# A change to a kernel

A Trainium2 kernel in Tile. Each change is traced through the code before it is run; then its result is given, and at the end why.

## The inputs

From the reference program:

~~~python
D_MODEL = 1024
BATCH = 1
SEQ = 512
DEPTH = 1
N_ATTN_HEADS = 8
HEAD_DIM = 64
D_ATTN = N_ATTN_HEADS * HEAD_DIM
MOBA_BLOCK = 256
MOBA_TOPK = 3
MOBA_QUERY_CHUNK = 32
SSM_GROUP = 16
D_SSM = D_MODEL - D_ATTN
N_SSM_GROUPS = D_SSM // SSM_GROUP
SSM_STATE = 64
DT_MIN = 1e-3
DT_MAX = 1e-1
D_MIX = D_ATTN + D_SSM
D_IN = 3 * D_ATTN + D_SSM
D_FF = 256 * ((8 * D_MODEL // 3 + 255) // 256)
RMS_EPS = 1e-6
NEG_INF = -1e30
kernel_name = 'hymba_moba_s5_macaron_layer'
_first_inputs = setup_inputs
_narrow_inputs = setup_inputs
~~~

The reference program's inputs, by name, type and shape:

~~~text
x: float32 [1, 512, 1024]
ffn1_pre_g: float32 [1, 1024]
ffn1_w_gate: float32 [1, 1024, 2816]
ffn1_w_up: float32 [1, 1024, 2816]
ffn1_w_down: float32 [1, 2816, 1024]
ffn1_post_g: float32 [1, 1024]
mix_pre_g: float32 [1, 1024]
w_in: float32 [1, 1024, 2048]
lam_re: float32 [1, 32, 64]
lam_im: float32 [1, 32, 64]
log_dt: float32 [1, 32]
b_re: float32 [1, 32, 64, 16]
b_im: float32 [1, 32, 64, 16]
c_re: float32 [1, 32, 16, 64]
c_im: float32 [1, 32, 16, 64]
d_skip: float32 [1, 32, 16]
w_glu: float32 [1, 512, 512]
b_glu: float32 [1, 512]
attn_out_g: float32 [1, 512]
ssm_out_g: float32 [1, 512]
w_out: float32 [1, 1024, 1024]
mix_post_g: float32 [1, 1024]
ffn2_pre_g: float32 [1, 1024]
ffn2_w_gate: float32 [1, 1024, 2816]
ffn2_w_up: float32 [1, 1024, 2816]
ffn2_w_down: float32 [1, 2816, 1024]
ffn2_post_g: float32 [1, 1024]
~~~

## The kernel

This version passes the check below. Parts that the changes do not touch are left out, as marked.

~~~python
import math
from contextlib import ExitStack
import numpy as np
import concourse.bass as bass
import concourse.tile as tile
from concourse import mybir
F32 = mybir.dt.float32
F32R = mybir.dt.float32r
AF = mybir.ActivationFunctionType
OP = mybir.AluOpType
AX = mybir.AxisListType
PSUM = bass.MemoryType.PSUM
P = 128
S = 512
D = 1024
F = 2816
NF = F // P
NK = D // P
EPS = 1e-6
H = 256
class Core:
    def __init__(self, tc, ctx):
        self.tc = tc
        self.nc = nc = tc.nc
        self.ctx = ctx
        self.const = ctx.enter_context(tc.tile_pool(name="const", bufs=1))
        self.ps = ctx.enter_context(tc.tile_pool(name="ps", bufs=8, space=PSUM))
        self.wk = ctx.enter_context(tc.tile_pool(name="wk", bufs=1))
        self.wp = ctx.enter_context(tc.tile_pool(name="wp", bufs=4))
        self.ident = self.const.tile([P, P], F32, name="ident")
        self.h = [self.const.tile([P, D], F32, name=f"h{t}") for t in range(4)]
        self.xh = self.const.tile([P, NK, S], F32R, name="xh")
        self.xl = self.const.tile([P, NK, S], F32R, name="xl")
        self.mhalf = self.const.tile([P, 1], F32, name="mhalf")
        nc.vector.memset(self.mhalf, -0.5)
        self.n = 0
    def bank(self, name):
        self.n += 1
        return self.ps.tile([P, 512], F32, tag="ps", name=f"{name}_{self.n}")
    def small(self, name, w=1):
        self.n += 1
        return self.wk.tile([P, w], F32, tag=f"sm{w}", bufs=16 if w == 1 else 8, name=f"{name}_{self.n}")
    def rsqrt(self, ss, add):
        v, rs = self.small("v"), self.small("rs")
        if ss.shape[1] == 2:
            self.nc.vector.scalar_tensor_tensor(v, ss[:, 0:1], add, ss[:, 1:2], op0=OP.add, op1=OP.add)
        else:
            self.nc.vector.tensor_reduce(v, ss, AX.X, OP.add)
            self.nc.vector.tensor_scalar(v, v, add, None, op0=OP.add)
        self.nc.gpsimd.tensor_tensor(rs, v, self.mhalf, OP.pow)
        return rs
    def t512(self, name):
        self.n += 1
        return self.wk.tile([P, 512], F32, tag="t512", bufs=6, name=f"{name}_{self.n}")
    def gain(self, row, scale=None):
        nc = self.nc
        self.n += 1
        g = self.wk.tile([P, D], F32, tag="g", bufs=2, name=f"g_{self.n}")
        self.tc.keep_in_program_order(nc.sync.dma_start(g, row.partition_broadcast(P)))
        if scale is not None:
            nc.vector.tensor_scalar(g, g, scale, None, op0=OP.mult)
        return g
    def load(self, src, w=1024):
        self.n += 1
        raw = self.wp.tile([P, 1024], F32, tag="w0", bufs=3, name=f"w0_{self.n}")[:, :w]
        self.nc.sync.dma_start(raw, src)
        return raw
    def weight(self, src, w=1024, raw=None, pool=None, eng=None):
        nc = self.nc
        if raw is None:
            raw = self.load(src, w)
        self.n += 1
        hi, lo = ((pool or self.wp).tile([P, 1024], F32R, tag=f"w{i}", name=f"w{i}_{self.n}")[:, :w] for i in (1, 2))
        nc.scalar.activation(hi, raw, AF.Copy)
        (eng or nc.vector).tensor_tensor(lo, raw, hi.bitcast(F32), OP.subtract)
        return hi, lo
    def pre_norm(self, t, g, on_dve=False):
        nc = self.nc
        ss = self.small("ss", 2)
        xn = [self.t512("xn") for _ in range(2)]
        with self.tc.high_priority(PRIO):
            for q in range(2):
                src = self.h[t][:, 512 * q:512 * q + 512]
                if on_dve:
                    nc.vector.tensor_tensor_reduce(xn[q], src, src, 1.0, 0.0, OP.mult, OP.add, ss[:, q:q + 1])
                else:
                    nc.scalar.activation(xn[q], src, AF.Square, accum_out=ss[:, q:q + 1])
            rs = self.rsqrt(ss, D * EPS)
            for q in range(2):
                c = slice(512 * q, 512 * q + 512)
                nc.vector.scalar_tensor_tensor(xn[q], self.h[t][:, c], rs, g[q] if isinstance(g, list) else g[:, c],
                                               op0=OP.mult, op1=OP.mult)
        def transposes():
            with self.tc.high_priority(PRIO):
                for q in range(2):
                    self.turn(t, q, xn[q])
        return transposes
    def turn(self, t, q, xn):
        nc = self.nc
        pt = self.bank("tp")
        for j in range(4):
            nc.tensor.transpose(pt[:, j * P:(j + 1) * P], xn[:, j * P:(j + 1) * P], self.ident)
        p3 = pt.rearrange("p (k c) -> p k c", k=4)
        hi, lo = (x[:, 4 * q:4 * q + 4, t * P:(t + 1) * P] for x in (self.xh, self.xl))
        nc.scalar.activation(hi, p3, AF.Copy)
        nc.vector.tensor_tensor(lo, p3, hi.bitcast(F32), OP.subtract)
    def mm3(self, out, ah, al, bh, bl, first, last):
        nc = self.nc
        nc.tensor.matmul(out, ah, bh, start=first, stop=False)
        nc.tensor.matmul(out, ah, bl, start=False, stop=False)
        nc.tensor.matmul(out, al, bh, start=False, stop=last)
    def proj_T(self, units, out, cols, ks=range(NK)):
        hi, lo = units
        c0, c1 = cols
        for k in ks:
            self.mm3(out[:, c0:c1], hi[:, k * P:(k + 1) * P], lo[:, k * P:(k + 1) * P],
                     self.xh[:, k, c0:c1], self.xl[:, k, c0:c1], k == 0, k == NK - 1)
    def halves(self, units, hooks):
        for half in range(2):
            for i, (u, pb) in enumerate(units):
                self.proj_T(u, pb, (half * H, half * H + H))
                if half == 0:
                    for f in hooks.get(i, ()):
                        f()
    def open_ffn(self, ctx, tab):
        def pool(name, c, bufs=1):
            self.n += 1
            return c.enter_context(self.tc.tile_pool(name=f"{name}_{self.n}", bufs=bufs, reuse_waits="tile"))
        self.hid = pool("hida", ctx)
        below, low, self.top = ExitStack(), ExitStack(), ExitStack()
        self.xsum = pool("xsum", below)
        self.filler = None
        if tab is not None:
            self.filler = tab.steps(pool("tab", self.top), self.nc.vector)
        def drain():
            for _ in self.filler or ():
                pass
            self.filler = None
            self.top.close()
            self.top = ExitStack()
        def first():
            drain()
            self.late = pool("hidb", low).tile([P, NF - HALF_F, S], F32, name=f"late_{self.n}")
            self.sum = pool("sum", self.top)
        def second():
            drain()
            p = pool("split", self.top, 3)
            if tab is not None:
                self.filler = tab.rest(pool("rest", self.top), self.xsum, self.nc.vector)
            return p
        def third():
            drain()
            low.close()
            below.close()
            return pool("last", self.top, LAST)
        self.open_first, self.open_second, self.open_third = first, second, third
    def ring(self, tag, n, dt):
        base = 3 if tag == "w0" else 4
        i = self.turns[tag] = self.turns.get(tag, -1) + 1
        self.n += 1
        own = i % (base + n) < base
        return (self.wp if own else self.sum).tile([P, 1024], dt, tag=tag, bufs=base if own else n, name=f"{tag}_{self.n}")
    def parts(self, src):
        nc = self.nc
        hi, lo = self.ring("w1", 1, F32R), self.ring("w2", 1, F32R)
        nc.scalar.activation(hi, src, AF.Copy)
        nc.vector.tensor_tensor(lo, src, hi.bitcast(F32), OP.subtract)
        return hi, lo
    def input_sums(self):
        nc = self.nc
        v = nc.vector
        self.n += 1
        tt = [self.xsum.tile([P, 2, 4, H], F32R, tag=f"t{i}", name=f"t{i}_{self.n}") for i in (1, 2, 4)]
        tt = [(t[:, 0], t[:, 1]) for t in tt]
        def at(x, a, b, r):
            return x[:, 4 * a + 2 * r:4 * a + 2 * r + 2, H * b:H * b + H]
        def whole(a, b, r):
            f = self.t512("b").rearrange("p (k c) -> p k c", k=2)
            v.tensor_tensor(f, at(self.xh, a, b, r).bitcast(F32), at(self.xl, a, b, r).bitcast(F32), OP.add)
            return f
        def sub(f, g, hi, lo):
            v.tensor_tensor(f, f, g, OP.subtract)
            nc.scalar.activation(hi, f, AF.Copy)
            v.tensor_tensor(lo, f, hi.bitcast(F32), OP.subtract)
        for r in range(2):
            t1, t2, t4 = ([x[:, 2 * r:2 * r + 2] for x in t] for t in tt)
            b11, b12 = whole(0, 0, r), whole(0, 1, r)
            sub(b12, b11, *t1)
            b22 = whole(1, 1, r)
            sub(b22, b12, *t2)
            b21 = whole(1, 0, r)
            sub(b21, b22, *t4)
        def third():
            for r in range(2):
                b22, b12 = whole(1, 1, r), whole(0, 1, r)
                sub(b22, b12, at(self.xh, 0, 1, r), at(self.xl, 0, 1, r))
        x = (self.xh, self.xl)
        return third, {1: (*x, 0, 0), 2: (*x, 4, 0), 3: (*x, 4, H), 7: (*x, 0, H),
                       5: (*tt[0], 0, 0), 6: (*tt[1], 0, 0), 4: (*tt[2], 0, 0)}
    def weight_sums(self, raws, spare):
        nc = self.nc
        v = nc.vector
        p, r = slice(0, 512), slice(512, 1024)
        w = [{} for _ in raws]
        for d, (ra, rb) in zip(w, raws):
            a = self.parts(ra)
            d[1], d[2] = (*a, 0), (*a, 4)
        for d, (ra, rb), s1 in zip(w, raws, spare):
            self.n += 1
            x = [self.sum.tile([P, 512], F32R, tag=f"s1{j}", bufs=2, name=f"s1{j}_{self.n}") for j in "hl"]
            v.tensor_tensor(s1, rb[:, p], rb[:, r], OP.add)
            nc.scalar.activation(x[0], s1, AF.Copy)
            v.tensor_tensor(x[1], s1, x[0].bitcast(F32), OP.subtract)
            d[5] = (*x, 0)
        for d, (ra, rb), s1 in zip(w, raws, spare):
            v.tensor_tensor(rb[:, p], ra[:, p], rb[:, p], OP.subtract)
            v.tensor_tensor(ra[:, p], s1, ra[:, p], OP.subtract)
            v.tensor_tensor(ra[:, r], ra[:, r], ra[:, p], OP.subtract)
            c = self.parts(ra)
            d[6], d[3] = (*c, 0), (*c, 4)
        for d, (ra, rb) in zip(w, raws):
            b = self.parts(rb)
            d[7], d[4] = (*b, 0), (*b, 4)
        return w
    def pairs(self, wgu, f0, hidden, sums, done):
        nc = self.nc
        v = nc.vector
        self.turns = {}
        lo, hi = slice(0, H), slice(H, 512)
        banks = [[self.bank(n) for n in ("c11", "c21", "c12", "p5")] for m in range(2)]
        for m in range(2):
            for i in (1, 2):
                nc.tensor.matmul(banks[m][i][:, lo], self.xh[:, 0, :P], self.xh[:, 0, lo], start=True, stop=True)
        third, x = sums
        for fa in range(f0, NF, 2):
# ... lines 236 to 243 left out
            def product(m, i, out, first, last):
                ah, al, ka = w[m][i]
                bh, bl, kb, c = x[i]
                for k in range(4):
                    s = slice((ka + k) * P, (ka + k + 1) * P)
                    t = slice(c, c + H)
                    for n, (l, r) in enumerate(((ah, bh), (ah, bl), (al, bh))):
                        nc.tensor.matmul(out, l[:, s], r[:, kb + k, t], start=first and k == 0 and n == 0,
                                         stop=last and k == 3 and n == 2, skip_group_check=True)
            p5, c22 = [None, None], [None, None]
            for i in (1, 5, 6, 2, 7, 3, 4):
                for m in range(2):
                    c11, c21, c12, tmp = (b[:, lo] for b in banks[m])
                    product(m, i, {1: c11, 2: c11, 5: tmp, 3: c12}.get(i, c21), i in (1, 5), i in (5, 2, 3, 4))
                    with self.tc.high_priority(PRIO):
                        if i == 1:
                            nc.scalar.activation(c21, c11, AF.Copy)
                        elif i == 5:
                            p5[m] = self.t512("p5")[:, lo]
                            nc.scalar.activation(p5[m], tmp, AF.Copy)
                        elif i == 6:
                            v.tensor_tensor(c12, c21, p5[m], OP.add)
                        elif i == 7:
                            c22[m] = self.t512("c22")[:, lo]
                            v.tensor_tensor(c22[m], c21, p5[m], OP.add)
                if i in (2, 7, 3, 4):
                    f, h = {2: (0, 0), 7: (1, 1), 3: (0, 1), 4: (1, 0)}[i]
                    src = c22 if i == 7 else [banks[m][{2: 0, 3: 2, 4: 1}[i]][:, lo] for m in range(2)]
                    done(fa + f, h, *src)
    def ffn(self, wgu, wd, gains, tail, hooks, first, direct, store=None):
        nc = self.nc
        hidden, gpost, pools, sums = [], [], [], []
        def evac(f, pg, pu):
            sg = self.t512("sg")
            h = self.hid.tile([P, S], F32, name=f"h{f}_{self.n}", tag=f"h{f}")
            nc.scalar.activation(sg, pg, AF.Silu)
            nc.vector.tensor_tensor(h, sg, pu, OP.mult)
            hidden.append(h)
            if f == 3:
                gpost.extend(gains())
            for _ in range(STEPS.get(f, 0)):
                next(self.filler or iter(()), None)
            if f == max(1, direct - 3):
                sums.append(self.input_sums())
            if f == direct - 2:
                self.open_first()
        NS = 2
        us = [(u, self.bank("gu")) for u in first]
        self.halves(us, hooks)
        for f in range(NS):
            evac(f, us[2 * f][1], us[2 * f + 1][1])
        for f in range(NS, direct):
            ug, uu = self.weight(wgu[f, 0]), self.weight(wgu[f, 1])
            pg, pu = self.bank("pg"), self.bank("pu")
            self.proj_T(ug, pg, (0, S))
            self.proj_T(uu, pu, (0, S))
            evac(f, pg, pu)
        hidden.extend(self.hid.tile([P, S], F32, name=f"h{f}_{self.n}", tag=f"h{f}") for f in range(direct, HALF_F))
        hidden.extend(self.late[:, f] for f in range(NF - HALF_F))
        def done(f, half, pg, pu):
            sg = self.t512("sg")[:, :H]
            c = slice(half * H, half * H + H)
            nc.scalar.activation(sg, pg, AF.Silu)
            nc.vector.tensor_tensor(hidden[f][:, c], sg, pu, OP.mult)
        self.pairs(wgu, direct, hidden, sums[0], done)
        pools.append(self.open_second())
        def split(k, pool, bufs):
            hi, lo = (pool.tile([P, S], F32R, tag=f"s{j}", bufs=bufs, name=f"s{j}_{self.n}") for j in "hl")
            nc.scalar.activation(hi, hidden[k], AF.Copy)
            nc.vector.tensor_tensor(lo, hidden[k], hi.bitcast(F32), OP.subtract)
            return hi, lo
        def mm(t, d, k, a, w):
            c = slice(d * 512, (d + 1) * 512)
            self.mm3(acc[t][d], a[0][:, t * P:(t + 1) * P], a[1][:, t * P:(t + 1) * P], w[0][:, c], w[1][:, c],
                     k == order[0], k == order[-1])
        order = [*range(HALF_F, NF), *range(HALF_F)]
        acc = [[self.bank("d") for d in range(2)] for t in range(4)]
        held = []
        for i, k in enumerate(order):
            if i == NF - HALF_F:
                pools.append(self.open_third())
            last = i >= NF - LAST
            a = split(k, pools[-1], 3 if len(pools) == 1 else LAST + 2)
# ... lines 327 to 353 left out
        left = []
# ... lines 355 to 363 left out
LAST = 5
DIRECT1 = 8
STEPS = {1: 1, 2: 1, 3: 2, 4: 2, 5: 4}
DIRECT2 = 4
PRIO = 400
HALF_F = 11
def lay_gate_up(wg, wu):
    def one(w):
        return w.reshape(NK, P, NF, P).transpose(2, 1, 0, 3).reshape(NF, P, NK * P)
    return np.ascontiguousarray(np.stack([one(wg), one(wu)], axis=1))
DRAM = bass.MemoryType.DRAM
E32 = float(np.float32(math.e))
EDEL = math.log(math.e) - math.log(E32)
MAGIC = 12582912.0
# ... lines 378 to 380 left out
PIF = 3.1415925
def cmul(eng, ore, oim, ar, ai, br, bi, t1, t2):
    eng.tensor_tensor(t1, ar, br, OP.mult)
    eng.tensor_tensor(t2, ai, bi, OP.mult)
    eng.tensor_tensor(ore, t1, t2, OP.subtract)
    eng.tensor_tensor(t1, ar, bi, OP.mult)
    eng.tensor_tensor(t2, ai, br, OP.mult)
    eng.tensor_tensor(oim, t1, t2, OP.add)
class Tables:
    def __init__(self, core, ctx, lam, bpad, bturn, cpad, dcol, i32):
        self.core, self.nc = core, core.nc
        self.lam, self.bpad, self.bturn, self.cpad, self.dcol, self.i32 = lam, bpad, bturn, cpad, dcol, i32
        dp = ctx.enter_context(core.tc.tile_pool(name="tabdram", bufs=1, space=DRAM))
        self.si = [dp.tile([4, P, 512], F32, name=f"si{j}") for j in range(2)]
        self.ca = [dp.tile([4, P, 512], F32, name=f"ca{j}") for j in range(2)]
        self.e = [dp.tile([4, P, 512], F32, name=f"e{j}") for j in range(2)]
        self.m = dp.tile([4, P, 224], F32, name="m")
        self.w = dp.tile([2, 4, 16 * P], F32, name="win")
        self.sm = core.const.tile([P, 16, 24], F32, name="ssm_small")
        self.ns = 0
    def s16(self):
        self.ns += 1
        return self.sm[:, :, self.ns - 1]
    def powe(self, x):
        nc = self.nc
        y, c = self.s16(), self.tmp
        nc.gpsimd.tensor_tensor(y, self.ebase, x, OP.pow)
        nc.vector.tensor_scalar(c, x, EDEL, 1.0, op0=OP.mult, op1=OP.add)
        nc.vector.tensor_tensor(y, y, c, OP.mult)
        return y
    def scalars(self, pool):
        nc = self.nc
        v = nc.vector
        self.tmp, self.ebase = self.s16(), self.s16()
        v.memset(self.ebase, E32)
        pk = pool.tile([P, 48], F32, name="lam")
        self.core.tc.keep_in_program_order(nc.sync.dma_start(pk, self.lam))
        lr, li, ldt = pk[:, 0:16], pk[:, 16:32], pk[:, 32:48]
        dt = self.powe(ldt)
# ... lines 420 to 426 left out
        v.tensor_scalar(n, ang, 1.0 / (2 * math.pi), MAGIC, op0=OP.mult, op1=OP.add)
        v.tensor_scalar(n, n, MAGIC, None, op0=OP.subtract)
        for c in (C1, C2, C3):
            v.scalar_tensor_tensor(ang, n, -c, ang, op0=OP.mult, op1=OP.add)
        v.tensor_scalar(ang, ang, PIF, -PIF, op0=OP.min, op1=OP.max)
        si, co = self.s16(), self.s16()
        nc.scalar.activation(si, ang, AF.Sin)
        nc.scalar.activation(co, ang, AF.Sin, scale=0.5)
# ... lines 435 to 455 left out
        t2 = self.s16()
        cmul(v, u2r, u2i, co, si, co, si, t, t2)
        cmul(v, self.u4r, self.u4i, u2r, u2i, u2r, u2i, t, t2)
    def steps(self, pool, vec):
        nc, core = self.nc, self.core
        self.scalars(pool)
        def bc(a, *n):
            a = a.unsqueeze(2) if len(n) == 1 else a
            return a.to_broadcast([P, 16, n[0]])
        win = pool.tile([P, 2, 4, 16], F32, name="win")
        wt = [pool.tile([P, 16], F32, name=f"wt{j}") for j in range(2)]
# ... lines 467 to 471 left out
        ab = [pool.tile([P, 16, 32], F32, name=f"ab{j}") for j in range(2)]
        t1, t2 = (pool.tile([P, 512], F32, name=f"tt{j}").rearrange("p (c x) -> p c x", c=16) for j in range(2))
        b0 = [pool.tile([P, 16, 32], F32, name=f"b0{j}") for j in range(2)]
        for j in range(2):
            core.tc.keep_in_program_order(nc.sync.dma_start(b0[j].rearrange("p c x -> p (c x)"), self.bpad[j]))
        cx = [pool.tile([P, 16, 5, 32], F32, name=f"cx{j}") for j in range(2)]
# ... lines 478 to 492 left out
        dc = pool.tile([P, 4], F32, name="dcol")
        core.tc.keep_in_program_order(nc.sync.dma_start(dc, self.dcol))
        i32 = pool.tile([P, 32], F32, name="i32")
        core.tc.keep_in_program_order(nc.sync.dma_start(i32, self.i32))
        pt = core.bank("si")
# ... lines 498 to 501 left out
        for q in range(4):
            mst = pool.tile([P, 224], F32, name=f"mst{q}")
# ... lines 504 to 517 left out
    def rest(self, pool, wide, vec):
        nc, core = self.nc, self.core
        tt = wide.tile([P, 2, 512], F32, tag="t4", name="ett")
        tt = [tt[:, j] for j in range(2)]
        et = [wide.tile([P, 16, P], F32, tag=f"t{j + 1}", name=f"e{j}") for j in range(2)]
# ... lines 523 to 537 left out
        for q in range(4):
            f, b = ([pool.tile([P, 512], F32, tag=f"{n}{j}", name=f"{n}{j}_{q}") for j in range(2)] for n in "fb")
# ... lines 540 to 544 left out
            t = [pool.tile([P, 512], F32, tag=f"st{j}", name=f"st{j}_{q}") for j in range(2)]
# ... lines 546 to 550 left out
PRIO_A = 5000
ORDER = """k0a X0 q0 X1 k0b v0 Y0 v1 S0 X2 v2 v3 S1 T0 Y1 k1a X3 k1b q1 P0 T1 q2a S2 Y2 S3 q2b P1 T2 k2 P2
T3 Y3 S4 S5 q3a q3b k3a k3b T4 P3 G0 S6 T5 S7 P4 G1 A0 T6 P5 G2 A1 P6 T7 G3 P7 A3 A2"""
def mixer(core, tab, wq, wv, ws, woa, woz, wg, cols, rmat, gpost, tail, hooks, ahead):
    nc, tc = core.nc, core.tc
    ctxl, ctxa, ctxb = ExitStack(), ExitStack(), ExitStack()
    DP = ctxl.enter_context(tc.tile_pool(name="mixd", bufs=1, space=DRAM))
    L = ctxl.enter_context(tc.tile_pool(name="mixl", bufs=1, reuse_waits="tile"))
    A = ctxa.enter_context(tc.tile_pool(name="mixa", bufs=1, reuse_waits="tile"))
    v = nc.vector
    cc = L.tile([P, 12], F32, name="cols")
    nc.sync.dma_start(cc, cols)
    ga, gz, bg = cc[:, 0:4], cc[:, 4:8], cc[:, 8:12]
    hb = L.tile([P, 4], F32, name="hb")
    v.tensor_scalar(hb, bg, 0.5, None, op0=OP.mult)
    rm = A.tile([P, 512], F32, name="rm")
    nc.sync.dma_start(rm, rmat)
    ones = L.tile([P, 1], F32, name="ones")
    v.memset(ones, 1.0)
    mh4 = L.tile([P, 4], F32, name="mh4")
    v.memset(mh4, -0.5)
    qs = L.tile([P, 4], F32, name="qs")
# ... lines 573 to 575 left out
    sd = DP.tile([4, P, 4, P], F32, name="sd")
    yd = DP.tile([4, P, 4, P], F32, name="yd")
    u4 = [A.tile([P, 4, P], F32, name=f"u4_{q}") for q in range(4)]
    quad = lambda name: core.t512(name).rearrange("p (c j) -> p c j", c=4)
    us = [(core.weight(ws[q]), core.bank("s")) for q in range(4)]
    core.halves(us, hooks)
    for q, (u, pb) in enumerate(us):
        sp = quad("sperm")
# ... lines 584 to 588 left out
    kl = [A.tile([P, S], F32R, name=f"kl{e}") for e in range(2)]
    for e in range(2):
        v.memset(kl[e][64 - 64 * e:128 - 64 * e].bitcast(F32), 0.0)
    def project(j, m, part):
        if part != "b":
            qk[j] = core.weight(wq[j, m]), core.bank("qk")
        u, pb = qk[j]
        core.proj_T(u, pb, (0, S), {"a": range(4), "b": range(4, 8)}.get(part, range(8)))
        if part == "a":
            return
        with tc.high_priority(PRIO_A):
            stack(j, m, pb)
    def stack(j, m, pb):
        for e in range(2):
            own, other = slice(64 * e, 64 * e + 64), slice(64 - 64 * e, 128 - 64 * e)
            t = qk[j, e] = A.tile([P, S], F32R, tag=f"qk{j}{e}", name=f"qk{j}{m}{e}")
            if j == 0:
                g = qs[own, m:m + 1]
                nc.scalar.activation(t[own], pb[own], AF.Copy, scale=g)
                v.scalar_tensor_tensor(t[other], pb[own], g, t[own].bitcast(F32), op0=OP.mult, op1=OP.subtract)
            else:
                nc.scalar.activation(t[own], pb[own], AF.Copy)
                nc.scalar.activation(t[other], pb[own], AF.Copy)
                v.tensor_tensor(kl[e][own], pb[own], t[own].bitcast(F32), OP.subtract)
    vn = [A.tile([P, 8, P], F32R, name=f"vn{t}") for t in range(4)]
# ... lines 614 to 617 left out
        hi, lo = core.weight(wv[u])
# ... lines 619 to 629 left out
    at = [L.tile([P, S], F32, name=f"at{m}") for m in range(4)]
    asum = L.tile([P, S], F32, name="asum")
# ... lines 632 to 634 left out
    def scores(hd):
# ... lines 636 to 638 left out
        sp = sps[hd] = A.tile([P, 1280], F32, tag="sp", bufs=2, name=f"sp{hd}")
# ... lines 640 to 655 left out
    def transposed(hd):
        sp = sps[hd]
        hi, lo = pts[hd] = [A.tile([P, 1280], F32R, tag=f"pt{j}", name=f"pt{j}{hd}") for j in range(2)]
# ... lines 659 to 686 left out
    yt = [L.tile([P, 4, P], F32, name=f"yt{q}") for q in range(4)]
    st = {}
    def state(q):
        def ld(src, tag):
            t = A.tile([P, 4, P], F32, tag=tag, bufs=2 if tag[:2] == "si" else 1, name=f"{tag}{q}")
            nc.sync.dma_start(t.rearrange("p a b -> p (a b)"), src)
            return t
# ... lines 694 to 701 left out
        t1, t2, t3, t4 = (quad("rt") for i in range(4))
# ... lines 703 to 709 left out
        hr, hi = (A.tile([P, 4, P], F32, tag=f"h{i}", name=f"h{i}_{q}") for i in range(2))
# ... lines 711 to 721 left out
        tm = A.tile([P, 4, P], F32, tag="tm", name=f"tm{q}")
# ... lines 723 to 726 left out
    def read(q):
        ca, tm, hr, hi = st[q]
        py = core.bank("y").rearrange("p (c j) -> p c j", c=4)
# ... lines 730 to 737 left out
        nc.scalar.activation(w, w, AF.Tanh, scale=math.sqrt(2 / math.pi))
        y4 = quad("y4")
        v.scalar_tensor_tensor(y4, w, 1.0, py, op0=OP.add, op1=OP.mult)
        nc.sync.dma_start(yd[q], y4)
        for c in range(4):
            nc.sync.dma_start(yt[q][32 * c:32 * c + 32], yd[q].rearrange("(t r) c j -> c r t j", t=4)[c])
    def split(src, gain, k):
        hi, lo = core.xh[:, k], core.xl[:, k]
        nc.scalar.activation(hi, src, AF.Copy, scale=gain)
        v.scalar_tensor_tensor(lo, src, gain, hi.bitcast(F32), op0=OP.mult, op1=OP.subtract)
    wgs, pu = [], []
    def glu(m):
        if m == 0:
            wgs.extend(core.weight(wg[i]) for i in range(2))
            for q in range(4):
                src = yt[q].rearrange("p t j -> p (t j)")
                nc.scalar.activation(core.xh[:, 4 + q], src, AF.Copy)
                v.tensor_tensor(core.xl[:, 4 + q], src, core.xh.bitcast(F32)[:, 4 + q], OP.subtract)
        pu.append(core.bank("u"))
        for q in range(4):
            whi, wlo = wgs[q // 2]
            c = (q % 2) * 512 + m * P
            core.mm3(pu[m], whi[:, c:c + P], wlo[:, c:c + P], core.xh[:, 4 + q], core.xl[:, 4 + q], q == 0, q == 3)
    order = ORDER
    ops = dict(v=project_v, X=state, Y=read, S=scores, T=transposed, P=weigh, G=glu,
               A=lambda m: split(at[m], ga[:, m:m + 1], m))
    for o in order.split():
        with tc.high_priority(PRIO_A) if o[0] in "STP" else ExitStack():
# ... lines 766 to 772 left out
    def token_scale(sums, mul, add):
        pb = core.bank("ss")
        for t in range(4):
            nc.tensor.matmul(pb[:, t:t + 1], sums[:, t * P:(t + 1) * P], ones, start=True, stop=True)
        vv, rs = core.small("vv", 4), core.small("rs4", 4)
        v.tensor_scalar(vv, pb[:, :4], mul, add, op0=OP.mult, op1=OP.add)
        nc.gpsimd.tensor_tensor(rs, vv, mh4, OP.pow)
        return rs
    ctxa.close()
    B = ctxb.enter_context(tc.tile_pool(name="mixb", bufs=1, reuse_waits="tile"))
    zsum = B.tile([P, S], F32, name="zsum")
    for m in range(4):
        th = B.tile([P, 4, P], F32, tag="th", bufs=2, name=f"th{m}")
        nc.scalar.activation(th.rearrange("p t j -> p (t j)"), pu[m], AF.Tanh, bias=hb[:, m:m + 1], scale=0.25)
        zn = B.tile([P, S], F32, tag="zn", bufs=2, name=f"zn{m}")
# ... lines 788 to 795 left out
    mt = [B.tile([P, D], F32, name=f"mt{t}") for t in range(4)]
    zp = ctxb.enter_context(tc.tile_pool(name="wz", bufs=4, reuse_waits="tile"))
# ... lines 798 to 800 left out
        pb = [core.bank("wo") for d in range(2)]
# ... lines 802 to 816 left out
    def finish(t):
        with tc.high_priority(PRIO):
            ss = core.small("ssm", 2)
            for d in range(2):
                nc.scalar.activation(core.t512("junk"), mt[t][:, d * 512:(d + 1) * 512], AF.Square, accum_out=ss[:, d:d + 1])
            rs = core.rsqrt(ss, D * EPS)
            for d in range(2):
                c = slice(d * 512, (d + 1) * 512)
                v.tensor_tensor(mt[t][:, c], mt[t][:, c], gpost[:, c], OP.mult)
                v.scalar_tensor_tensor(core.h[t][:, c], mt[t][:, c], rs, core.h[t][:, c], op0=OP.mult, op1=OP.add)
        return tail(t)
# ... lines 828 to 832 left out
    left = [finish(0)]
    half_out(1, 1)
    left.append(finish(1))
    half_out(2, 1)
    left[0]()
    left.append(finish(2))
    half_out(3, 0)
    left[1]()
    ahead()
    half_out(3, 1)
    left.append(finish(3))
    ctxb.close()
    ctxl.close()
    return left[2:]
def lay_cols(w):
    k, m = w.shape
    return np.ascontiguousarray(w.reshape(k // P, P, m // P, P).transpose(2, 1, 0, 3).reshape(m // P, P, k))
def lay_rows(w, n):
    k, m = w.shape
    return np.ascontiguousarray(w.reshape(k // (P * n), n, P, m).transpose(0, 2, 1, 3).reshape(k // (P * n), P, n * m))
def lay_pair(x):
    return x.reshape(16, 2, 64).transpose(1, 2, 0).reshape(P, 16)
def lay_pad(x):
    y = np.zeros((2, 64, 16, 2, 16), x.dtype)
    z = x.reshape(16, 2, 64, 16)
    for g in range(2):
        y[g, :, :, g] = z[:, g].transpose(1, 0, 2)
    return y.reshape(P, 512)
def _lay(i):
    a = {k: np.asarray(v)[0] for k, v in i.items()}
    win, wo = a["w_in"], a["w_out"]
    out = dict(x=a["x"], ident=np.eye(P, dtype=np.float32))
    for f in (1, 2):
        n = f"ffn{f}_"
        out[f"wgu{f}"] = lay_gate_up(a[n + "w_gate"], a[n + "w_up"])
        out[f"wd{f}"] = a[n + "w_down"].reshape(NF, P, D)
    out["gains"] = np.stack([a[n] for n in ("ffn1_pre_g", "ffn1_post_g", "mix_pre_g", "mix_post_g", "ffn2_pre_g", "ffn2_post_g")])
    rel = np.arange(512)[None, :] - 384 - np.arange(P)[:, None]
    out["rmat"] = np.where(rel <= 0, rel, -1e30).astype(np.float32)
    out["i32"] = np.tile(np.eye(32, dtype=np.float32), (4, 1))
    out["lam"] = np.concatenate([lay_pair(a["lam_re"]), lay_pair(a["lam_im"]),
                                 lay_pair(np.repeat(a["log_dt"][:, None], 64, 1))], 1)
    out["bpad"] = np.stack([lay_pad(a["b_re"]), lay_pad(a["b_im"])])
    turn = out["bpad"].reshape(2, P, 16, 32).transpose(0, 3, 2, 1).reshape(2, 32, 16 * P)
    out["bturn"] = np.tile(turn, (1, 4, 1))
    out["cpad"] = np.stack([lay_pad(a["c_re"].transpose(0, 2, 1)), lay_pad(a["c_im"].transpose(0, 2, 1))])
    out["dcol"] = a["d_skip"].reshape(4, P).T
    out["cols"] = np.concatenate([a[n].reshape(4, P).T for n in ("attn_out_g", "ssm_out_g", "b_glu")], 1)
    out["wq"] = np.stack([lay_cols(win[:, :512]), lay_cols(win[:, 512:1024])])
    out["wv"] = lay_rows(win[:, 1024:1536], 2)
    out["ws"] = lay_cols(win[:, 1536:])
    for j, n in enumerate(("woa", "woz")):
        out[n] = np.stack([lay_rows(wo[512 * j:512 * j + 512, d * 512:d * 512 + 512], 2) for d in range(2)])
    out["wg"] = lay_rows(a["w_glu"], 2)
    return {k: np.ascontiguousarray(v) for k, v in out.items()}
WARM = (19, 3, 8, 3)
def layer(tc, ctx, a, out):
    nc = tc.nc
    c = Core(tc, ctx)
    sctx = ExitStack()
    sp = sctx.enter_context(tc.tile_pool(name="start", bufs=1))
    one = nc.const_aps.tensor(1.0, [P, 256], mybir.dt.bfloat16)
    row = sp.tile([1, D], F32, name="g0row")
    r32 = sp.tile([1, P], F32, name="r32")
    nc.vector.memset(r32, 32.0)
    gains = a["gains"]
    nc.sync.dma_start(c.h[0], a["x"][:P])
    nc.sync.dma_start(row, gains[0:1])
    nc.sync.dma_start(c.h[1], a["x"][P:2 * P])
    nc.sync.dma_start(c.ident, a["ident"])
    raws = [c.load(a["wgu1"][0, j]) for j in range(2)]
    for t in range(2, 4):
        nc.sync.dma_start(c.h[t], a["x"][t * P:(t + 1) * P])
    raws += [c.load(a["wgu1"][1, j]) for j in range(2)]
    tab = Tables(c, ctx, a["lam"], a["bpad"], a["bturn"], a["cpad"], a["dcol"], a["i32"])
    warm = c.bank("warm")
    def warm_up(n):
        for _ in range(n):
            nc.tensor.matmul(warm[:, :256], one[:, :P], one, start=True, stop=True)
    g = [c.bank("g0") for _ in range(2)]
    with tc.manual_schedule(engines={mybir.EngineType.DVE, mybir.EngineType.Activation}):
        warm_up(WARM[0])
        for q in range(2):
            nc.tensor.matmul(g[q], r32, row[:, 512 * q:512 * q + 512], start=True, stop=True)
        warm_up(WARM[1])
        ss, xn = [c.small("ss", 2) for t in range(2)], [[c.t512("xn") for q in range(2)] for t in range(2)]
        w0 = [c.wp.tile([P, 1024], F32R, tag=f"w{i}", name=f"first{i}") for i in (1, 2)]
        col = lambda q: slice(512 * q, 512 * q + 512)
        def square(t, q):
            src = c.h[t][:, col(q)]
            if t == 0 and q == 1:
                nc.vector.tensor_tensor_reduce(xn[t][q], src, src, 1.0, 0.0, OP.mult, OP.add, ss[t][:, q:q + 1])
            else:
                nc.scalar.activation(xn[t][q], src, AF.Square, accum_out=ss[t][:, q:q + 1])
        def scaled(t, q):
            nc.vector.scalar_tensor_tensor(xn[t][q], c.h[t][:, col(q)], rs[t], g[q], op0=OP.mult, op1=OP.mult)
        def split0(q):
            nc.scalar.activation(w0[0][:, col(q)], raws[0][:, col(q)], AF.Copy)
            nc.gpsimd.tensor_tensor(w0[1][:, col(q)], raws[0][:, col(q)], w0[0][:, col(q)].bitcast(F32), OP.subtract)
        square(0, 0)
        square(0, 1)
        rs = [c.rsqrt(ss[0], D * EPS)]
        square(1, 0)
        square(1, 1)
        scaled(0, 0)
        scaled(0, 1)
        rs.append(c.rsqrt(ss[1], D * EPS))
        c.turn(0, 0, xn[0][0])
        warm_up(WARM[3])
        split0(0)
        scaled(1, 0)
        scaled(1, 1)
        c.turn(0, 1, xn[0][1])
        split0(1)
        warm_up(WARM[2])
        c.turn(1, 0, xn[1][0])
        c.turn(1, 1, xn[1][1])
        first = [w0, c.weight(None, raw=raws[1])]
        left = [c.pre_norm(2, g)]
        first.append(c.weight(None, raw=raws[2]))
        left.append(c.pre_norm(3, g, on_dve=True))
        first.append(c.weight(None, raw=raws[3]))
    sctx.close()
    gn = []
    def load_gains():
        gn.append(c.gain(gains[2], 32.0))
        return [c.gain(gains[1])]
    with ExitStack() as s:
        c.open_ffn(s, tab)
        left = c.ffn(a["wgu1"], a["wd1"], load_gains, lambda t: c.pre_norm(t, gn[0]), {1: left[:1], 2: left[1:]},
                     first, DIRECT1)
    gp, gn = c.gain(gains[3], 32.0), c.gain(gains[4], 32.0)
    first = []
    left = mixer(c, tab, *(a[n] for n in ("wq", "wv", "ws", "woa", "woz", "wg", "cols", "rmat")), gp,
                 lambda t: c.pre_norm(t, gn), {0: left[:1], 2: left[1:]},
                 lambda: first.extend(c.weight(a["wgu2"][f, j]) for f in range(2) for j in range(2)))
    with ExitStack() as s:
        c.open_ffn(s, None)
        c.ffn(a["wgu2"], a["wd2"], lambda: [c.gain(gains[5])], None, {0: left[:1], 2: left[1:]}, first, DIRECT2, out)
def kernel(**inputs):
    import concourse.bacc as _bacc
    from concourse.bass_utils import run_bass_kernel_spmd as _run
    arrays = _lay(inputs)
    nc = _bacc.Bacc("TRN2", target_bir_lowering=False, num_devices=1, dynamic_dma_scratch_size=1024)
    aps = {n: nc.dram_tensor("in_" + n, x.shape, mybir.dt.from_np(x.dtype), kind="ExternalInput").ap()
           for n, x in arrays.items()}
    out = nc.dram_tensor("out_h", (S, D), F32, kind="ExternalOutput").ap()
    with tile.TileContext(nc, schedule_with_timeline_sim=True) as tc, tc.manual_schedule(engines={mybir.EngineType.PE, mybir.EngineType.Pool}), ExitStack() as ctx:
        layer(tc, ctx, aps, out)
    r = _run(nc, [{"in_" + n: x for n, x in arrays.items()}], core_ids=[0])
    return r.results[0]["out_h"].reshape(1, S, D)
~~~

## The check

Each version is built for the chip and then run in the instruction-level simulator with its race detector on. The run must end, and the outputs must be finite and agree with the reference within bounds. A version can fail by a data race, a semaphore race, a deadlock, NaN or inf, wrong values, a read of memory that it has not written, or a refusal by the build. The simulator fills memory that was never written with NaN and refuses most reads of bytes that still belong to an earlier tile. Tile gives a tile its slot at its first write; tiles of one tag take their slots in the order in which the code first writes them, while other ready work may be reordered; a deadlock over slots is found when the kernel is built. The race detector takes semaphore waits and drains, with what follows from them, as order. Queue order serves between TensorE's matmuls and transposes, except in the row-tile case below; on another engine it does not order a compute instruction's write after an earlier compute instruction's read, whatever the distance. It also counts as data races, when nothing orders them, two engines on one PSUM bank and 32-partition quadrant, reads included; two matmuls from different row tiles of one tiling mode into one bank and quadrant; and two Pool instructions in which different Q7 cores both read or both write the same 16 partitions, the cores being counted from each operand's start partition. A wait on an engine's compute instruction covers its earlier compute instructions. Most reads of SBUF or PSUM bytes last written under another tensor's name are refused, padding included.

## Change 1, to the kernel above

~~~diff
--- before.py
+++ after.py
@@ -34,12 +34,13 @@
         self.mhalf = self.const.tile([P, 1], F32, name="mhalf")
         nc.vector.memset(self.mhalf, -0.5)
         self.n = 0
+        self.xf = None
     def bank(self, name):
         self.n += 1
         return self.ps.tile([P, 512], F32, tag="ps", name=f"{name}_{self.n}")
     def small(self, name, w=1):
         self.n += 1
-        return self.wk.tile([P, w], F32, tag=f"sm{w}", bufs=16 if w == 1 else 8, name=f"{name}_{self.n}")
+        return self.wk.tile([P, w], F32, tag=f"sm{w}", bufs=12 if w == 1 else 8, name=f"{name}_{self.n}")
     def rsqrt(self, ss, add):
         v, rs = self.small("v"), self.small("rs")
         if ss.shape[1] == 2:
@@ -104,6 +105,65 @@
         hi, lo = (x[:, 4 * q:4 * q + 4, t * P:(t + 1) * P] for x in (self.xh, self.xl))
         nc.scalar.activation(hi, p3, AF.Copy)
         nc.vector.tensor_tensor(lo, p3, hi.bitcast(F32), OP.subtract)
+    def open_x(self, ctx, gcol):
+        pool = ctx.enter_context(self.tc.tile_pool(name="xf", bufs=1, reuse_waits="tile"))
+        self.xf = [pool.tile([P, NK, H], F32, name=f"xf{j}") for j in range(2)]
+        self.gcol = gcol
+    def turn_x(self, t, q, rows):
+        nc = self.nc
+        pt = self.bank("tp")
+        for j in range(4):
+            nc.tensor.transpose(pt[:, j * P:(j + 1) * P], rows[:, j * P:(j + 1) * P], self.ident)
+        k = slice(4 * q, 4 * q + 4)
+        f = self.xf[t // 2][:, k, t % 2 * P:t % 2 * P + P]
+        nc.vector.tensor_tensor(f, pt.rearrange("p (k c) -> p k c", k=4),
+                                self.gcol[:, k].unsqueeze(2).to_broadcast([P, 4, P]), OP.mult)
+        nc.scalar.activation(self.xh[:, k, t * P:(t + 1) * P], f, AF.Copy)
+    def low_x(self, t, q):
+        k = slice(4 * q, 4 * q + 4)
+        c = slice(t * P, (t + 1) * P)
+        f = self.xf[t // 2][:, k, t % 2 * P:t % 2 * P + P]
+        self.nc.vector.tensor_tensor(self.xl[:, k, c], f, self.xh[:, k, c].bitcast(F32), OP.subtract)
+    def norm_x(self, t, on_dve=False):
+        nc = self.nc
+        ss = self.small("ss", 2)
+        xn = [self.t512("xn") for _ in range(2)]
+        with self.tc.high_priority(PRIO):
+            for q in range(2):
+                self.square(t, q, xn[q], ss, on_dve)
+            rs = self.rsqrt(ss, D * EPS)
+            for q in range(2):
+                nc.scalar.activation(xn[q], self.h[t][:, 512 * q:512 * q + 512], AF.Copy, scale=rs)
+        def transposes():
+            with self.tc.high_priority(PRIO):
+                for q in range(2):
+                    self.turn_x(t, q, xn[q])
+                    self.low_x(t, q)
+        return transposes
+    def square(self, t, q, junk, ss, on_dve):
+        src = self.h[t][:, 512 * q:512 * q + 512]
+        if on_dve:
+            self.nc.vector.tensor_tensor_reduce(junk, src, src, 1.0, 0.0, OP.mult, OP.add, ss[:, q:q + 1])
+        else:
+            self.nc.scalar.activation(junk, src, AF.Square, accum_out=ss[:, q:q + 1])
+    def late_norm(self, banks):
+        nc = self.nc
+        v = nc.vector
+        diag = self.t512("diag")
+        for t in range(2):
+            v.tensor_scalar(diag[:, t * P:(t + 1) * P], self.ident, self.rs[t], None, op0=OP.mult)
+        pb = banks[-1][:, H:]
+        nc.tensor.matmul(pb, nc.const_aps.tensor(1.0, [P, P], F32), diag[:, :H], start=True, stop=True)
+        rsb = self.t512("rsb")[:, :H]
+        nc.scalar.activation(rsb, pb, AF.Copy)
+        for b in banks:
+            v.tensor_tensor(b[:, :H], b[:, :H], rsb, OP.mult)
+        for q in range(2):
+            k = slice(4 * q, 4 * q + 4)
+            f = self.xf[0][:, k]
+            v.tensor_tensor(f, f, rsb.unsqueeze(1).to_broadcast([P, 4, H]), OP.mult)
+            nc.scalar.activation(self.xh[:, k, :H], f, AF.Copy)
+            v.tensor_tensor(self.xl[:, k, :H], f, self.xh[:, k, :H].bitcast(F32), OP.subtract)
     def mm3(self, out, ah, al, bh, bl, first, last):
         nc = self.nc
         nc.tensor.matmul(out, ah, bh, start=first, stop=False)
@@ -115,13 +175,22 @@
         for k in ks:
             self.mm3(out[:, c0:c1], hi[:, k * P:(k + 1) * P], lo[:, k * P:(k + 1) * P],
                      self.xh[:, k, c0:c1], self.xl[:, k, c0:c1], k == 0, k == NK - 1)
-    def halves(self, units, hooks):
+    def halves(self, units, hooks, by_part=False):
         for half in range(2):
             for i, (u, pb) in enumerate(units):
-                self.proj_T(u, pb, (half * H, half * H + H))
+                if half == 0 and i == 0 and by_part:
+                    pairs = ((u[0], self.xh), (u[0], self.xl), (u[1], self.xh))
+                    for n, (a, b) in enumerate(pairs):
+                        for k in range(NK):
+                            self.nc.tensor.matmul(pb[:, :H], a[:, k * P:(k + 1) * P], b[:, k, :H],
+                                                  start=n == 0 and k == 0, stop=n == 2 and k == NK - 1)
+                else:
+                    self.proj_T(u, pb, (half * H, half * H + H))
                 if half == 0:
                     for f in hooks.get(i, ()):
                         f()
+            if half == 0 and by_part:
+                self.late_norm([pb for u, pb in units])
     def open_ffn(self, ctx, tab):
         def pool(name, c, bufs=1):
             self.n += 1
@@ -172,6 +241,23 @@
         self.n += 1
         tt = [self.xsum.tile([P, 2, 4, H], F32R, tag=f"t{i}", name=f"t{i}_{self.n}") for i in (1, 2, 4)]
         tt = [(t[:, 0], t[:, 1]) for t in tt]
+        x = (self.xh, self.xl)
+        moving = {1: (*x, 0, 0), 2: (*x, 4, 0), 3: (*x, 4, H), 7: (*x, 0, H),
+                  5: (*tt[0], 0, 0), 6: (*tt[1], 0, 0), 4: (*tt[2], 0, 0)}
+        if self.xf is not None:
+            (b11, b21), (b12, b22) = ((f[:, 0:4], f[:, 4:8]) for f in self.xf)
+            self.xf = None
+            def parts(f, hi, lo):
+                nc.scalar.activation(hi, f, AF.Copy)
+                v.tensor_tensor(lo, f, hi.bitcast(F32), OP.subtract)
+            v.tensor_tensor(b22, b22, b12, OP.subtract)
+            v.tensor_tensor(b12, b12, b11, OP.subtract)
+            parts(b12, *tt[0])
+            v.tensor_tensor(b11, b22, b11, OP.add)
+            parts(b11, *tt[1])
+            v.tensor_tensor(b21, b21, b11, OP.subtract)
+            parts(b21, *tt[2])
+            return lambda: parts(b22, x[0][:, 0:4, H:], x[1][:, 0:4, H:]), moving
         def at(x, a, b, r):
             return x[:, 4 * a + 2 * r:4 * a + 2 * r + 2, H * b:H * b + H]
         def whole(a, b, r):
@@ -194,9 +280,7 @@
             for r in range(2):
                 b22, b12 = whole(1, 1, r), whole(0, 1, r)
                 sub(b22, b12, at(self.xh, 0, 1, r), at(self.xl, 0, 1, r))
-        x = (self.xh, self.xl)
-        return third, {1: (*x, 0, 0), 2: (*x, 4, 0), 3: (*x, 4, H), 7: (*x, 0, H),
-                       5: (*tt[0], 0, 0), 6: (*tt[1], 0, 0), 4: (*tt[2], 0, 0)}
+        return third, moving
     def weight_sums(self, raws, spare):
         nc = self.nc
         v = nc.vector
@@ -283,13 +367,13 @@
                 gpost.extend(gains())
             for _ in range(STEPS.get(f, 0)):
                 next(self.filler or iter(()), None)
-            if f == max(1, direct - 3):
+            if f == max(1, direct - 4):
                 sums.append(self.input_sums())
             if f == direct - 2:
                 self.open_first()
         NS = 2
         us = [(u, self.bank("gu")) for u in first]
-        self.halves(us, hooks)
+        self.halves(us, hooks, self.xf is not None)
         for f in range(NS):
             evac(f, us[2 * f][1], us[2 * f + 1][1])
         for f in range(NS, direct):
@@ -396,7 +480,7 @@
         self.e = [dp.tile([4, P, 512], F32, name=f"e{j}") for j in range(2)]
         self.m = dp.tile([4, P, 224], F32, name="m")
         self.w = dp.tile([2, 4, 16 * P], F32, name="win")
-        self.sm = core.const.tile([P, 16, 24], F32, name="ssm_small")
+        self.sm = core.const.tile([P, 16, 22], F32, name="ssm_small")
         self.ns = 0
     def s16(self):
         self.ns += 1
@@ -867,6 +951,7 @@
         out[f"wgu{f}"] = lay_gate_up(a[n + "w_gate"], a[n + "w_up"])
         out[f"wd{f}"] = a[n + "w_down"].reshape(NF, P, D)
     out["gains"] = np.stack([a[n] for n in ("ffn1_pre_g", "ffn1_post_g", "mix_pre_g", "mix_post_g", "ffn2_pre_g", "ffn2_post_g")])
+    out["g0col"] = a["ffn1_pre_g"].reshape(NK, P).T
     rel = np.arange(512)[None, :] - 384 - np.arange(P)[:, None]
     out["rmat"] = np.where(rel <= 0, rel, -1e30).astype(np.float32)
     out["i32"] = np.tile(np.eye(32, dtype=np.float32), (4, 1))
@@ -885,74 +970,55 @@
         out[n] = np.stack([lay_rows(wo[512 * j:512 * j + 512, d * 512:d * 512 + 512], 2) for d in range(2)])
     out["wg"] = lay_rows(a["w_glu"], 2)
     return {k: np.ascontiguousarray(v) for k, v in out.items()}
-WARM = (19, 3, 8, 3)
+WARM = (19, 3, 6)
 def layer(tc, ctx, a, out):
     nc = tc.nc
     c = Core(tc, ctx)
-    sctx = ExitStack()
-    sp = sctx.enter_context(tc.tile_pool(name="start", bufs=1))
+    sx = ExitStack()
     one = nc.const_aps.tensor(1.0, [P, 256], mybir.dt.bfloat16)
-    row = sp.tile([1, D], F32, name="g0row")
-    r32 = sp.tile([1, P], F32, name="r32")
-    nc.vector.memset(r32, 32.0)
     gains = a["gains"]
     nc.sync.dma_start(c.h[0], a["x"][:P])
-    nc.sync.dma_start(row, gains[0:1])
+    nc.sync.dma_start(c.ident, a["ident"])
+    gcol = c.const.tile([P, NK], F32, name="gcol")
+    nc.sync.dma_start(gcol, a["g0col"])
     nc.sync.dma_start(c.h[1], a["x"][P:2 * P])
-    nc.sync.dma_start(c.ident, a["ident"])
     raws = [c.load(a["wgu1"][0, j]) for j in range(2)]
     for t in range(2, 4):
         nc.sync.dma_start(c.h[t], a["x"][t * P:(t + 1) * P])
     raws += [c.load(a["wgu1"][1, j]) for j in range(2)]
     tab = Tables(c, ctx, a["lam"], a["bpad"], a["bturn"], a["cpad"], a["dcol"], a["i32"])
     warm = c.bank("warm")
+    c.open_x(sx, gcol)
     def warm_up(n):
         for _ in range(n):
             nc.tensor.matmul(warm[:, :256], one[:, :P], one, start=True, stop=True)
-    g = [c.bank("g0") for _ in range(2)]
     with tc.manual_schedule(engines={mybir.EngineType.DVE, mybir.EngineType.Activation}):
         warm_up(WARM[0])
-        for q in range(2):
-            nc.tensor.matmul(g[q], r32, row[:, 512 * q:512 * q + 512], start=True, stop=True)
-        warm_up(WARM[1])
-        ss, xn = [c.small("ss", 2) for t in range(2)], [[c.t512("xn") for q in range(2)] for t in range(2)]
+        nc.vector.tensor_scalar(gcol, gcol, 32.0, None, op0=OP.mult)
+        for t in range(2):
+            for q in range(2):
+                c.turn_x(t, q, c.h[t][:, 512 * q:512 * q + 512])
+            warm_up(WARM[1 + t])
         w0 = [c.wp.tile([P, 1024], F32R, tag=f"w{i}", name=f"first{i}") for i in (1, 2)]
         col = lambda q: slice(512 * q, 512 * q + 512)
-        def square(t, q):
-            src = c.h[t][:, col(q)]
-            if t == 0 and q == 1:
-                nc.vector.tensor_tensor_reduce(xn[t][q], src, src, 1.0, 0.0, OP.mult, OP.add, ss[t][:, q:q + 1])
-            else:
-                nc.scalar.activation(xn[t][q], src, AF.Square, accum_out=ss[t][:, q:q + 1])
-        def scaled(t, q):
-            nc.vector.scalar_tensor_tensor(xn[t][q], c.h[t][:, col(q)], rs[t], g[q], op0=OP.mult, op1=OP.mult)
-        def split0(q):
+        for q in range(2):
             nc.scalar.activation(w0[0][:, col(q)], raws[0][:, col(q)], AF.Copy)
-            nc.gpsimd.tensor_tensor(w0[1][:, col(q)], raws[0][:, col(q)], w0[0][:, col(q)].bitcast(F32), OP.subtract)
-        square(0, 0)
-        square(0, 1)
-        rs = [c.rsqrt(ss[0], D * EPS)]
-        square(1, 0)
-        square(1, 1)
-        scaled(0, 0)
-        scaled(0, 1)
-        rs.append(c.rsqrt(ss[1], D * EPS))
-        c.turn(0, 0, xn[0][0])
-        warm_up(WARM[3])
-        split0(0)
-        scaled(1, 0)
-        scaled(1, 1)
-        c.turn(0, 1, xn[0][1])
-        split0(1)
-        warm_up(WARM[2])
-        c.turn(1, 0, xn[1][0])
-        c.turn(1, 1, xn[1][1])
+        for q in range(2):
+            for t in range(2):
+                c.low_x(t, q)
+        for q in range(2):
+            nc.vector.tensor_tensor(w0[1][:, col(q)], raws[0][:, col(q)], w0[0][:, col(q)].bitcast(F32), OP.subtract)
         first = [w0, c.weight(None, raw=raws[1])]
-        left = [c.pre_norm(2, g)]
+        left = [c.norm_x(2)]
         first.append(c.weight(None, raw=raws[2]))
-        left.append(c.pre_norm(3, g, on_dve=True))
+        left.append(c.norm_x(3, on_dve=True))
         first.append(c.weight(None, raw=raws[3]))
-    sctx.close()
+        c.rs = []
+        for t in range(2):
+            ss = c.small("ss", 2)
+            for q in range(2):
+                c.square(t, q, warm, ss, False)
+            c.rs.append(c.rsqrt(ss, D * EPS))
     gn = []
     def load_gains():
         gn.append(c.gain(gains[2], 32.0))
@@ -961,6 +1027,7 @@
         c.open_ffn(s, tab)
         left = c.ffn(a["wgu1"], a["wd1"], load_gains, lambda t: c.pre_norm(t, gn[0]), {1: left[:1], 2: left[1:]},
                      first, DIRECT1)
+    sx.close()
     gp, gn = c.gain(gains[3], 32.0), c.gain(gains[4], 32.0)
     first = []
     left = mixer(c, tab, *(a[n] for n in ("wq", "wv", "ws", "woa", "woz", "wg", "cols", "rmat")), gp,
~~~

### Trace

1. The diff in order.
 - `Core.__init__` adds `self.xf = None`. Tag `sm1` drops from 16 to 12 slots.
 - New methods are `open_x` (pool `xf`, two [128, 8, 256] F32 tiles), `turn_x`, `low_x`, `norm_x`, `square` and `late_norm`. They touch tags `ps`, `t512`, `sm1`, `sm2`, and also `xh`, `xl`, `xf`, `gcol`.
 - `halves` gains `by_part`. Unit 0 of half 0 runs in another matmul order, and `late_norm` follows half 0.
 - `input_sums` gains a branch that works in place on `xf`.
 - `ffn` calls `input_sums` at `direct - 4` and passes `by_part`.
 - `ssm_small` shrinks from 24 to 22 columns. `_lay` adds `g0col`.
 - `layer` drops pool `start`, the `g0` banks and the Pool split. It transposes raw x for t = 0, 1, uses `norm_x` for t = 2, 3, and computes the statistics of t = 0, 1 last, with `warm` as junk output. `sx.close()` follows ffn1.

2. Start of the layer. `g0col` is `reshape(NK, P).T`, so `gcol[p, k]` is the gain of feature 128k + p. DMA writes it, then `tensor_scalar(gcol, gcol, 32.0, ...)` scales it before any `turn_x`. For t = 0, q = 0, four F32 transposes fill one `tp` bank. `f` is `xf[0][:, 0:4, 0:128]`, the other operand is [128, 4] broadcast to [128, 4, 128], and only one tensor input is PSUM. For t = 3, q = 1, `f` is `xf[1][:, 4:8, 128:256]`. Each region of `xh` and `xf` is written before `low_x` reads it, under its own name.

3. Is the scale right? For t = 2, 3, `norm_x` multiplies rows by (ss + D·EPS)^-0.5, and `gcol` supplies 32 = sqrt(1024) times the gain: the complete RMS norm. For t = 0, 1, `rs` is missing until `late_norm`. A row scale of x is a column scale of the transposed projection, so half 0 may be corrected after its sums finish.

4. `late_norm`. `diag[:, 0:256]` holds two scaled identities. The matmul with all ones gives out[p, c] = rs[c] on all 128 partitions for tokens 0 to 255, F32 against F32. Each unit bank's columns 0:256 are multiplied by `rsb`. Then `xf[0]` is scaled, and `xh`, `xl` columns 0:256 are rewritten. Later reads `proj_T(ug, pg, (0, S))` get normalised data. The rewrite comes after the half-0 matmuls in trace order, so Tile makes it wait for them.

5. Does the statistic matmul destroy unit 3's sum? `pb = banks[-1][:, H:]` with `start=True` clears the whole bank's bits. The Trainium skill's PSUM page states that bits, not data, are cleared. Unit 3's columns 0:256 already ended with k = 7 and `last`. The second half starts its own group at columns 256:512 only after `nc.scalar.activation(rsb, pb, AF.Copy)`, a tracked read. The data survives.

6. PSUM collisions: DVE scales columns 0:256 of unit 0's bank while PE wants columns 256:512 of it. These share bank and quadrants. The operands belong to one tile, and Tile serialises same-bank pairs of engines within a tensor. ACT writing `warm` follows the PE warm-ups in the same way. That write is fp32, which is legal for ScalarE.

7. `by_part`: pairs are hi·xh, hi·xl, lo·xh. Start falls at n = 0, k = 0 and stop at n = 2, k = 7: 24 matmuls, the same three products as `mm3`. The hooks' transposes use other banks.

8. Could bank slots lock? First writes run warm, tp ×4, gu0, gu1, tp, tp, gu2, tp, tp, gu3. The ninth tile reuses `warm`'s slot or a freed `tp`. `warm` ends with four ACT squares inside the manual block; ACT there needs h0, h1, the raws and h2, h3, nothing from a later PE instruction. There is no cycle.

9. `t512` has six slots: xn for t = 2 and t = 3 take four, diag and rsb two. The xn tiles are freed by transposes before `late_norm`. For `sm1`, four `rsqrt` calls take eight of twelve slots. The readers of `rs[0]` and `rs[1]` are the diag writes, which precede any thirteenth tile. `raws[3]` reuses the first raw's slot, and that raw is split before `raws[3]` is consumed. No wait points backwards.

10. `input_sums`. With original blocks, `b22` becomes b22−b12, `b12` becomes b12−b11 (the old t1), `b11` becomes b22−b12+b11 (the old t2), and `b21` becomes b21 minus that (the old t4). The third step splits `b22`, i.e. b22−b12, into `xh[:, 0:4, H:]`, which is what the old `third` wrote. Shapes are all [128, 4, 256]. It runs at f = 4, after `late_norm`. `self.xf = None` sends ffn2 down the old path, where max(1, 0) = 1 as before. `xf` lives until `sx.close()` after ffn1.

11. Space, in bytes per partition.
 - const: 512 + 3·16384 + 32 + 1408 + 32 = 51136.
 - wk: 384 + 256 + 256 + 12288 + 8192 = 21376. wp: 45056. Running total 117568.
 - xf 16384, hida 22528, xsum 24576: 181056. With hidb 22528: 203584.
 - The visible `sum` tags add 16384: 219968. The `w0` ring count lies in left-out lines; two slots would give 228160.
 - Second phase: split 12288 and visible `rest` tags 12288, again 228160.
 - 224 KiB less the 1024 scratch is 228352, so at most 192 bytes remain on these figures. The shrinkage in `sm1` (128) and `ssm_small` (128) is what brings it under. Tab phase: 181056 + about 37344 = 218400.
 No overrun follows from printed lines.

12. Is 22 columns enough for `s16`? Parts of scalars are left out, so the count cannot be formed; nothing printed exceeds 22. The left-out lines of pairs, ffn and rest are likewise not guessed.

13. Pool order: the removed GpSimd split is now DVE work, and only the `pow` instructions stay, each on [128, 1] operands from partition 0, so each core keeps its own partitions. The removed `g0` banks had no remaining readers.

14. Forecast: no fault follows from the printed lines. The riskiest new access is the statistic in columns 256:512 of unit 3's live bank, closed by the rule that `start` clears bits only and by the tracked `rsb` read. The residual doubts are the space margin of at most 192 bytes and the unseen `s16` count. A pass is expected.

Verdict before the run: it passes the check (chance of passing: 80 in 100).

### Result

The version passed the check. It also gave the right result on a Trainium2 chip.

## Why change 1 passed

A near version deadlocked:

~~~text
DeadlockException: Deadlock detected!
Tile t1_81_962 (needed by I-970, InstActivation from kernel.py::269) is waiting for a slot of tag 't1' of pool 'xsum_30' (bufs=1); all of that tag's slots are held by t1_67_810.
Tile t2_81_963 (needed by I-975, InstActivation from kernel.py::269) is waiting for a slot of tag 't2' of pool 'xsum_30' (bufs=1); all of that tag's slots are held by t2_67_811.
Tile t4_81_964 (needed by I-980, InstActivation from kernel.py::269) is waiting for a slot of tag 't4' of pool 'xsum_30' (bufs=1); all of that tag's slots are held by t4_67_812.
[cut]
~~~

From that version to this one:

~~~diff
--- before.py
+++ after.py
@@ -368,5 +368,5 @@
             for _ in range(STEPS.get(f, 0)):
                 next(self.filler or iter(()), None)
-            if f == max(1, direct - (4 if self.xf is not None else 3)):
+            if f == max(1, direct - 4):
                 sums.append(self.input_sums())
             if f == direct - 2:
~~~

The place that could most easily have broken is the trigger of `input_sums`, because that method now changes the state it depends on: it executes `self.xf = None`. The passing line `if f == max(1, direct - 4):` reads no such state. In ffn1 `direct` is 8, so it fires at f = 4 alone. In ffn2 `direct` is 4, so it fires at f = 1 alone.

The near version tested `direct - (4 if self.xf is not None else 3)`. It fires at f = 4. The call then clears `self.xf`, the expression becomes 5, and it fires again at f = 5.

The second call allocates new t1, t2 and t4 tiles in `xsum`, which has `bufs=1`. This matches the message: t1_81, t2_81 and t4_81 wait for slots held by t1_67, t2_67 and t4_67. The held tiles are the operands that `self.pairs(wgu, direct, hidden, sums[0], done)` reads, so they cannot be released before `pairs`.

The rest of the cycle is cut from the message. Likely the second call's `t512` tiles starve the evacuations that must run before `pairs`, with PE in manual order.

The deciding rule comes from the message and the code: one slot per tag, held until the last reader. The near version yields no program, so nothing of it reaches a chip.

The trace in hindsight. The forecast was right. Step 10 decided it: the trigger gives f = 4 in ffn1 and f = 1 in ffn2, and `self.xf = None` was noted. It did not say that the trigger must fire once per ffn, which is what the near version broke.

Step 13 is false in "only the `pow` instructions stay, each on [128, 1] operands". `powe` works on [128, 16] columns and `token_scale` on [128, 4]. The printed ones all start at partition 0.

Step 11's sums recount correctly, but two `w0` slots were a guess, so the 192-byte margin is not established. Step 12 rested on left-out lines of `scalars`. The pass settles that the space fits and that 22 `s16` columns suffice for this kernel.

To carry over. When a trigger condition in an unrolled loop tests state that the triggered call clears, evaluate it again for the following trips. A second call that first-writes `bufs=1` tags still held for later readers can deadlock the build.
